# Causal depthwise convolution: one more channel chunk moved from VectorE taps to TensorE group matmuls, with the scratch layout and waits changed to match

A Trainium2 kernel in raw Bass, reviewed for correctness before it was run.

## The reference

~~~python
import jax, jax.numpy as jnp
from jax import lax
import numpy as np
D_MODEL = 1024
BATCH = 1
SEQ = 256
DEPTH = 2
N_MIXERS = 2
N_RET_LAYERS = (DEPTH + 1) // 2
N_CONV_LAYERS = DEPTH // 2
RET_HEADS = D_MODEL // 256
RET_QK_DIM = D_MODEL // RET_HEADS
RET_V_DIM = 2 * D_MODEL // RET_HEADS
RET_CHUNK = 128
ROPE_BASE = 10000.0
CONV_WIDTH = 31
FF_DIM = 7 * D_MODEL // 2
N_EXPERTS = 8
TOP_K = 2
EPS = 1e-6
kernel_name = "hybrid_retention_conformer_moe"
def rmsnorm(x, g):
    xf = x.astype(jnp.float32)
    y = xf * lax.rsqrt(jnp.mean(xf * xf, axis=-1, keepdims=True) + EPS) * g.astype(jnp.float32)
    return y.astype(x.dtype)
def rope(t, positions):
    half = t.shape[-1] // 2
    inv = ROPE_BASE ** (-jnp.arange(half, dtype=jnp.float32) / half)
    ang = positions.astype(jnp.float32)[..., None] * inv
    c = jnp.cos(ang)[:, :, None, :]
    s = jnp.sin(ang)[:, :, None, :]
    t1, t2 = t[..., :half], t[..., half:]
    return jnp.concatenate([t1 * c - t2 * s, t2 * c + t1 * s], axis=-1)
def chunkwise_retention(q, k, v):
    B, S, H, _ = q.shape
    C = RET_CHUNK
    N = S // C
    log_gamma = jnp.log1p(-(2.0 ** (-5.0 - jnp.arange(H, dtype=jnp.float32))))
    idx = jnp.arange(C, dtype=jnp.float32)
    rel = idx[:, None] - idx[None, :]
    decay = jnp.where(rel[None] >= 0,
                      jnp.exp(jnp.maximum(rel, 0.0)[None] * log_gamma[:, None, None]), 0.0)
    xi = jnp.exp((idx + 1.0)[None, :] * log_gamma[:, None])
    zeta = jnp.exp((C - 1.0 - idx)[None, :] * log_gamma[:, None])
    gamma_c = jnp.exp(C * log_gamma)
    def to_chunks(t):
        return t.reshape(B, N, C, H, t.shape[-1]).transpose(1, 0, 3, 2, 4)
    def step(state, inp):
        qc, kc, vc = inp
        scores = jnp.einsum('bhcd,bhmd->bhcm', qc, kc) * decay[None]
        intra = jnp.einsum('bhcm,bhmv->bhcv', scores, vc)
        cross = jnp.einsum('bhcd,bhdv->bhcv', qc, state) * xi[None, :, :, None]
        new_state = state * gamma_c[None, :, None, None] + jnp.einsum(
            'bhmd,bhmv->bhdv', kc * zeta[None, :, :, None], vc)
        return new_state, intra + cross
    state0 = jnp.zeros((B, H, q.shape[-1], v.shape[-1]), jnp.float32)
    _, out = lax.scan(step, state0, (to_chunks(q), to_chunks(k), to_chunks(v)))
    return out.transpose(1, 0, 3, 2, 4).reshape(B, S, H, v.shape[-1])
def retention_mixer(h, positions, w_in, w_out):
    B, S, _ = h.shape
    proj = h @ w_in
    qk_w = RET_HEADS * RET_QK_DIM
    v_w = RET_HEADS * RET_V_DIM
    q = proj[..., :qk_w]
    k = proj[..., qk_w:2 * qk_w]
    v = proj[..., 2 * qk_w:2 * qk_w + v_w]
    g = proj[..., 2 * qk_w + v_w:]
    q = rope(q.reshape(B, S, RET_HEADS, RET_QK_DIM).astype(jnp.float32), positions)
    k = rope(k.reshape(B, S, RET_HEADS, RET_QK_DIM).astype(jnp.float32), positions) * (RET_QK_DIM ** -0.5)
    v = v.reshape(B, S, RET_HEADS, RET_V_DIM).astype(jnp.float32)
    o = chunkwise_retention(q, k, v)
    mu = jnp.mean(o, axis=-1, keepdims=True)
    var = jnp.mean(jnp.square(o - mu), axis=-1, keepdims=True)
    o = ((o - mu) * lax.rsqrt(var + EPS)).reshape(B, S, v_w).astype(h.dtype)
    return (jax.nn.silu(g) * o) @ w_out
def conv_module(h, w_pw1, b_pw1, w_dw, b_dw, ln_g, ln_b, w_pw2, b_pw2):
    a = h @ w_pw1 + b_pw1
    u = a[..., :D_MODEL] * jax.nn.sigmoid(a[..., D_MODEL:])
    u = lax.conv_general_dilated(
        u, w_dw[:, None, :], window_strides=(1,), padding=[(CONV_WIDTH - 1, 0)],
        dimension_numbers=('NWC', 'WIO', 'NWC'), feature_group_count=D_MODEL) + b_dw
    uf = u.astype(jnp.float32)
    mu = jnp.mean(uf, axis=-1, keepdims=True)
    var = jnp.mean(jnp.square(uf - mu), axis=-1, keepdims=True)
    un = ((uf - mu) * lax.rsqrt(var + EPS) * ln_g.astype(jnp.float32) + ln_b.astype(jnp.float32)).astype(h.dtype)
    return jax.nn.silu(un) @ w_pw2 + b_pw2
def swiglu(h, w_gu, w_down):
    gu = h @ w_gu
    return (jax.nn.silu(gu[..., :FF_DIM]) * gu[..., FF_DIM:]) @ w_down
def moe_swiglu(h, w_router, w_gu, w_down):
    logits = (h @ w_router).astype(jnp.float32)
    top_vals, top_idx = lax.top_k(logits, TOP_K)
    gates = jax.nn.softmax(top_vals, axis=-1)
    comb = jnp.sum(jax.nn.one_hot(top_idx, N_EXPERTS, dtype=jnp.float32) * gates[..., None],
                   axis=-2).astype(h.dtype)
    y = jnp.zeros_like(h)
    for e in range(N_EXPERTS):
        y = y + comb[..., e:e + 1] * swiglu(h, w_gu[e], w_down[e])
    return y
def setup_inputs(seed: int = 0) -> dict:
    key = jax.random.key(seed)
    ks = jax.random.split(key, 20)
    f32 = jnp.float32
    D, F, E = D_MODEL, FF_DIM, N_EXPERTS
    ret_in = 2 * RET_HEADS * RET_QK_DIM + 2 * RET_HEADS * RET_V_DIM
    ret_v = RET_HEADS * RET_V_DIM
    def nrm(k, shape, fan_in):
        return jax.random.normal(k, shape, f32) * (fan_in ** -0.5)
    def gain(k, shape):
        return 1.0 + 0.02 * jax.random.normal(k, shape, f32)
    def bias(k, shape):
        return 0.02 * jax.random.normal(k, shape, f32)
    return {
        "x": jax.random.normal(ks[0], (BATCH, SEQ, D), f32),
        "positions": jnp.broadcast_to(jnp.arange(SEQ, dtype=jnp.int32)[None, :], (BATCH, SEQ)),
        "norm_mix_g": gain(ks[1], (DEPTH, D)),
        "norm_ffn_g": gain(ks[2], (DEPTH, D)),
        "final_norm_g": gain(ks[3], (D,)),
        "ret_w_in": nrm(ks[4], (N_RET_LAYERS, D, ret_in), D),
        "ret_w_out": nrm(ks[5], (N_RET_LAYERS, ret_v, D), ret_v),
        "conv_w_pw1": nrm(ks[6], (N_CONV_LAYERS, D, 2 * D), D),
        "conv_b_pw1": bias(ks[7], (N_CONV_LAYERS, 2 * D)),
        "conv_w_dw": nrm(ks[8], (N_CONV_LAYERS, CONV_WIDTH, D), CONV_WIDTH),
        "conv_b_dw": bias(ks[9], (N_CONV_LAYERS, D)),
        "conv_ln_g": gain(ks[10], (N_CONV_LAYERS, D)),
        "conv_ln_b": bias(ks[11], (N_CONV_LAYERS, D)),
        "conv_w_pw2": nrm(ks[12], (N_CONV_LAYERS, D, D), D),
        "conv_b_pw2": bias(ks[13], (N_CONV_LAYERS, D)),
        "ffn_w_gu": nrm(ks[14], (N_RET_LAYERS, D, 2 * F), D),
        "ffn_w_down": nrm(ks[15], (N_RET_LAYERS, F, D), F),
        "moe_w_router": nrm(ks[16], (N_CONV_LAYERS, D, E), D),
        "moe_w_gu": nrm(ks[17], (N_CONV_LAYERS, E, D, 2 * F), D),
        "moe_w_down": nrm(ks[18], (N_CONV_LAYERS, E, F, D), F),
    }
def reference(x, positions, norm_mix_g, norm_ffn_g, final_norm_g, ret_w_in, ret_w_out,
              conv_w_pw1, conv_b_pw1, conv_w_dw, conv_b_dw, conv_ln_g, conv_ln_b,
              conv_w_pw2, conv_b_pw2, ffn_w_gu, ffn_w_down, moe_w_router, moe_w_gu, moe_w_down):
    h = x
    for i in range(DEPTH):
        j = i // N_MIXERS
        hn = rmsnorm(h, norm_mix_g[i])
        if i % N_MIXERS == 0:
            h = h + retention_mixer(hn, positions, ret_w_in[j], ret_w_out[j])
        else:
            h = h + conv_module(hn, conv_w_pw1[j], conv_b_pw1[j], conv_w_dw[j], conv_b_dw[j],
                                conv_ln_g[j], conv_ln_b[j], conv_w_pw2[j], conv_b_pw2[j])
        hn = rmsnorm(h, norm_ffn_g[i])
        if i % 2 == 0:
            h = h + swiglu(hn, ffn_w_gu[j], ffn_w_down[j])
        else:
            h = h + moe_swiglu(hn, moe_w_router[j], moe_w_gu[j], moe_w_down[j])
    return rmsnorm(h, final_norm_g)
_drawn_inputs = setup_inputs
def setup_inputs(seed=0):
    import zlib
    import numpy as np
    out = dict(_drawn_inputs(seed))
    spreads = {}
    factors = {'final_norm_g': 9.07,
     'conv_b_pw1': 3.942,
     'conv_ln_g': 2.844,
     'conv_ln_b': 6.661,
     'conv_b_pw2': 4.827}
    for name, (base, spread) in spreads.items():
        noise = np.random.default_rng([zlib.crc32(name.encode()), seed]).standard_normal(out[name].shape)
        drawn = base * np.exp(spread * noise) if base else spread * noise
        out[name] = __import__('jax').numpy.asarray(drawn.astype(out[name].dtype))
    for name, factor in factors.items():
        out[name] = (out[name] * factor).astype(out[name].dtype)
    return out
~~~

## The kernel before

This version passed the check below.

Parts that the change does not touch are left out, as marked.

~~~python
import numpy as np
import concourse.bass as bass
from concourse import mybir
from contextlib import ExitStack
SEQ, D, P = 256, 1024, 128
TILES = SEQ // P
HEADS, DQK, DV = 4, 256, 512
FF, NE = 3584, 8
TAPS = 31
EPS = 1e-6
BANK = 512
DC = D // P
RAW, SPLIT = 6, 3
BLK = 2048
STEPS = FF // BANK
STEP_BLOCKS = 6
B_OUT = 2 * (6 * D // BANK)
B_FFN = B_OUT + 2 * D // 256
B_PW1 = B_FFN + STEPS * STEP_BLOCKS
B_PW2 = B_PW1 + 8
B_MOE = B_PW2 + 4
PAD = TAPS - 1
PHASE = (PAD + SEQ) // 2
FULL, HALF_FULL = 1, 2
FEW, WIDE = 3, 4
MOE_BLOCKS = STEPS * STEP_BLOCKS
HALF = P // 2
VECTOR_CHUNKS = 4
GROUPS = 2 * (DC - VECTOR_CHUNKS)
EARLY_GROUPS = 5
SHIFTS = (TAPS + 1) // 2
QUARTER = D // 4
SOLO, MAINS, SIDE = 3, 4, 7
B_MAIN = B_MOE + SOLO * MOE_BLOCKS
S_MAIN = STEPS + SOLO * STEPS
MIXED = 8
ROUND = STEPS + 2
def trunk(nc, x, positions, norm_mix_g, norm_ffn_g, final_norm_g, ret_w_in, ret_w_out, conv_w_pw1,
          conv_b_pw1, conv_w_dw, conv_b_dw, conv_ln_g, conv_ln_b, conv_w_pw2, conv_b_pw2, ffn_w_gu,
          ffn_w_down, moe_w_router, moe_w_gu, moe_w_down, c_mats, c_freq, c_decay, c_route, out):
    f32, f32r, i32 = mybir.dt.float32, mybir.dt.float32r, mybir.dt.int32
    ALU, ACT, AX = mybir.AluOpType, mybir.ActivationFunctionType, mybir.AxisListType
    ctx = ExitStack()
    with ctx:
        ctx.enter_context(nc.allow_non_contiguous_dma(reason="small vectors"))
        cursor = [(nc.sbuf_base + 63) // 64 * 64]
        def at(name, shape, dt, where=None):
            size = int(np.prod(shape[1:])) * 4
            off = cursor[0] if where is None else where
            if where is None:
                cursor[0] += (size + 63) // 64 * 64
            assert off + size <= nc.sbuf_usable_end, (name, off + size)
            return nc.alloc_sbuf_tensor_at(name, shape, dt, offset=off)
        raw = [at(f"raw{i}", [P, BLK], f32) for i in range(RAW)]
        whi = [at(f"whi{i}", [P, BLK], f32r) for i in range(SPLIT)]
        wlo = [at(f"wlo{i}", [P, BLK], f32r) for i in range(SPLIT)]
        res = at("res", [P, TILES, D], f32)
        z_at = cursor[0]
        z = at("z", [P, TILES, D], f32)
        xt_at = cursor[0]
        xx = at("xx", [P, DC, TILES, 2 * P], f32r)
        xh, xl, xmix = xx[:, :, :, 0:P], xx[:, :, :, P:2 * P], xx[:, :, :, HALF:HALF + P]
        gains_at = cursor[0]
        gains = at("gains", [P, 2, D], f32)
        mats = at("mats", [P, 6, P], f32)
        ident, earlier, ones, iota, fold, share = (mats[:, i, :] for i in range(6))
        small = at("small", [48, P], f32)
        smallT = at("smallT", [P, 48], f32)
        wdw = at("wdw", [124, 2, P], f32)
        wdwT = at("wdwT", [P, TAPS * DC], f32)
        ss = at("ss", [P, 2], f32)
        group_bias = at("group_bias", [P, GROUPS], f32, cursor[0] - 32)
        ms = at("ms", [P, 2], f32)
        rstd = at("rstd", [P, 2], f32)
        lnv = at("lnv", [P, 2, 2], f32)
        mhalf = at("mhalf", [P, 8], f32)
        stage_at = cursor[0]
        o_at = stage_at
        one_row = at("one_row", [1, P], f32, o_at)
        qk = at("qk", [P, 2, TILES, D], f32, o_at)
        o = at("o", [P, HEADS, TILES, DV], f32, o_at)
        qT = at("qT", [P, 2 * HEADS, SEQ], f32, xt_at)
        kT = at("kT", [P, 2 * HEADS, SEQ], f32, xt_at + 8192)
        oTl = at("oTl", [P, 16, SEQ], f32r, xt_at)
        v_at = o_at + 16384
        v = at("v", [P, HEADS, TILES, DV], f32, v_at)
        oTh = at("oTh", [P, 16, SEQ], f32r, v_at)
        sg = at("sg", [P, HEADS, TILES, DV], f32, v_at + 16384)
        r_at = v_at + 32768
        decay = at("decay", [P, HEADS, 384], f32, r_at)
        cs = at("cs", [P, 2, TILES, P], f32, r_at + 6144)
        ang = at("ang", [P, 3, TILES, P], f32, r_at + 8192)
        S = at("S", [P, 2, 384], f32, r_at + 8192)
        stat = at("stat", [P, 8, 6], f32, r_at + 11264)
        mv = at("mv", [P, 8, 2], f32, r_at + 11520)
        gr = at("gr", [P, 2, 8], f32, r_at + 11648)
        posi = at("posi", [P, TILES], i32, r_at + 11776)
        posf = at("posf", [P, TILES], f32, r_at + 11840)
        tmp = at("tmp", [P, 2, BANK], f32, r_at + 11904)
        freq = at("freq", [P, P], f32, r_at + 16000)
        hT = at("hT", [P, 4, TILES, 2 * P], f32r, stage_at)
        hTh, hTl, hTmix = hT[:, :, :, 0:P], hT[:, :, :, P:2 * P], hT[:, :, :, HALF:HALF + P]
        sgate = at("sgate", [P, TILES, BANK], f32, stage_at + 8192)
        hid = at("hid", [P, TILES, BANK], f32, stage_at + 12288)
        gate_in, up_in = sgate[:, 0, :], hid[:, 0, :]
        gateT = sgate[:, 1, 0:2 * P].rearrange("p (c n) -> p c n", c=4)
        hidT = hid[:, 1, 0:2 * P].rearrange("p (c n) -> p c n", c=4)
        gate_sum = sgate[:, 1, 2 * P:4 * P].rearrange("p (c n) -> p c n", c=4)
        up_sum = hid[:, 1, 2 * P:4 * P].rearrange("p (c n) -> p c n", c=4)
        conv_at = stage_at + 16384
        sig_tiles = [at("sig0", [P, 2, SEQ], f32, stage_at + 8192),
                     at("sig1", [P, 2, SEQ], f32, conv_at + 24576 + 16384)]
        y = at("y", [P, DC, SEQ], f32, z_at)
        sq = at("sq", [P, DC, SEQ], f32, conv_at + 8192)
        unread = at("unread", [P, TILES, D], f32, conv_at + 16384)
        unread3 = at("unread3", [P, TILES, D], f32, conv_at)
        uT = at("uT", [P, VECTOR_CHUNKS, PAD + SEQ], f32, stage_at + 10240)
        most_phases = at("most_phases", [P, GROUPS - 1, PHASE], f32, gains_at)
        last_phases = at("last_phases", [P, PHASE], f32, stage_at + 14816)
        phases = [most_phases[:, g, :] for g in range(GROUPS - 1)] + [last_phases[:, :]]
        group_taps = at("group_taps", [P, GROUPS, TAPS + 1], f32, conv_at + 46208)
        group_mats = [at(f"group_mats{g}", [P, SHIFTS * P], f32, where) for g, where in enumerate(
            [conv_at + 32768, conv_at, conv_at + 8192, conv_at + 16384, conv_at + 24576, stage_at, xt_at, xt_at + 8192])]
        bias2 = at("bias2", [P, D], f32, conv_at + 16384 + 9152 + 8192)
        warm = lnv[:, 0, :]
        diag = at("diag", [P, 8, P], f32, stage_at + 8192)
        hT32 = at("hT32", [P, DC, SEQ], f32, conv_at + 16384)
        m_at = conv_at + 24576
        yh = at("yh", [P, 2, D], f32r, m_at)
        yl = at("yl", [P, 2, D], f32r, m_at + 8192)
        spare = [at("spare0", [P, BLK], f32, m_at), at("spare1", [P, BLK], f32, conv_at + 8192),
                 at("spare2", [P, BLK], f32, m_at + 8192), at("spare3", [P, BLK], f32, conv_at + 16384)]
        ring = raw + spare
        onehot = at("onehot", [P, TILES, 2 * P], f32r, m_at + 16384)
        onehotT = at("onehotT", [P, 2, SEQ], f32r, m_at + 18432)
        identr = at("identr", [P, P], f32r, m_at + 20480)
        wr = at("wr", [P, DC, NE], f32, m_at + 20992)
        route = at("route", [P, NE * NE + 2 * NE], f32, m_at + 26048)
        perm = at("perm", [P, NE, NE], f32, m_at + 20992)
        sorted4 = at("sorted4", [P, 4, NE], f32, m_at + 21504)
        lg = at("lg", [P, TILES, NE], f32, m_at + 21504)
        srt = at("srt", [P, TILES, 8], f32, m_at + 21568)
        lgT = at("lgT", [NE, SEQ], f32, m_at + 21632)
        w64 = at("w64", [P, 2, TILES, 64], f32, m_at + 21632)
        rk = at("rk", [P, 8, TILES, NE], f32, m_at + 22656)
        tot = at("tot", [P, 4], f32, m_at + 23168)
        comb = at("comb", [P, TILES, NE + 1], f32, m_at + 23232)
        plan = at("plan", [P, 3, NE + 1], i32, m_at + 23360)
        planf = at("planf", [P, 6, NE], f32, m_at + 23488)
        slot = at("slot", [P, NE, 2 * TILES, 2], f32, m_at + 23680)
        zeros = at("zeros", [P, BANK], f32r, m_at + 24000)
        z_rows = nc.dram_tensor("z_rows", (SEQ + 1, D), f32, kind="Internal").ap()
        table = nc.dram_tensor("slot_table", (2 * NE * P, 1), f32, kind="Internal").ap()
        by_slot = table.rearrange("(p n) o -> p (n o)", p=P)
        xg = at("xg", [P, 4, D], f32, conv_at)
        fill = at("fill", [P, 2 * NE], f32, m_at + 21248)
        token = at("token", [P, 3], f32, m_at + 21312)
# ... lines 158 to 166 left out
        folded = at("folded", [P, NE, 2], f32, m_at + 22144)
        last_yh = at("last_yh", [P, D], f32r, conv_at + 8192)
        last_yl = at("last_yl", [P, D], f32r, conv_at + 12288)
        xb0 = at("xb0", [P, DC, 2 * P], f32r, conv_at + 16384)
        xb1 = at("xb1", [P, DC, 2 * P], f32r, z_at)
        acc = at("acc", [P, D], f32, m_at + 12288)
        side_hid = at("side_hid", [P, TILES, BANK], f32, conv_at + 4096)
        side_hT = at("side_hT", [P, 4, TILES, 2 * P], f32r, conv_at + 8192)
        side_onehot = at("side_onehot", [P, TILES, 2 * P], f32r, gains_at + 4096)
        side_onehotT = at("side_onehotT", [P, 2, SEQ], f32r, gains_at + 6144)
        X = [xx[:, :, 0, :], xx[:, :, 1, :], xb0, xb1]
        bank = [ctx.enter_context(nc.psum_tensor(f"bank{i}", [P, BANK], f32)) for i in range(8)]
        def sem(name):
            return ctx.enter_context(nc.semaphore(name))
        arrived = [sem(f"arrived{i}") for i in range(RAW)]
        spare_in = [sem(f"spare_in{i}") for i in range(len(spare))]
        hi_done = sem("hi_done")
        lo_done = sem("lo_done")
        pe_done = sem("pe_done")
        whi_read = sem("whi_read")
        L = {n: sem(f"ld_{n}") for n in ("x0", "x1", "pos", "gain0", "gain1", "gain2", "gain3", "gain4", "mats", "ident",
# ... lines 188 to 224 left out
        u_done = sem("u_done")
        early_mats = sem("early_mats")
        late_mats = sem("late_mats")
        phases_done = sem("phases_done")
        tap_done = sem("tap_done")
        tap_seq = sem("tap_seq")
        y_pe = sem("y_pe")
        pad_set = sem("pad_set")
        y_done = sem("y_done")
        mu_ps = sem("mu_ps")
        yc_done = sem("yc_done")
        sq_done = sem("sq_done")
# ... lines 237 to 308 left out
        QKT = [6, 7, 0, 1, 2, 3, 4, 5]
        OB = [0, 2, 0, 0]
        DOWN_R = [[bank[2], bank[3]], [bank[4], bank[5]]]
        DOWN = [[bank[4], bank[5]], [bank[6], bank[7]]]
# ... lines 313 to 316 left out
        SCAT = bank[4:8]
        SCAT_MAIN = [bank[1], bank[4], bank[3], bank[5]]
        ROWS_MAIN = [bank[0], bank[2]]
        SCAT_LAST = [bank[0], bank[2], bank[4], bank[5]]
        SIDE_BANKS = [bank[1], bank[3]]
        SIDE_DOWN = [[bank[6], bank[7]], [bank[1], bank[3]]]
        SCAT_SIDE = [bank[6], bank[7], bank[1], bank[3]]
        SIDE_ROWS = [b[:, :].rearrange("p (c t n) -> p c t n", c=2, t=2) for b in SCAT_SIDE]
        FIRST_RING = [(B_MOE + i) % RAW for i in range(RAW)] + [RAW + i for i in range(len(spare))]
        def home(block, six=0):
            turn_of = block - B_MOE
            if not isinstance(six, int) or not 0 <= turn_of < MOE_BLOCKS:
                return block % RAW
            return FIRST_RING[turn_of % (len(ring) if turn_of < MOE_BLOCKS - RAW else MOE_BLOCKS - RAW)]
        def user_before(block):
            return max((b for b in range(block) if home(b) == home(block)), default=-1)
# ... lines 333 to 343 left out
        PARTS = 3
# ... lines 345 to 364 left out
        def _(sp):
            for t in range(TILES):
                sp.dma_start(res[:, t, :], x[0, t * P:(t + 1) * P, :]).then_inc(L[f"x{t}"], 16)
            def load(base, src, six=0):
# ... lines 369 to 371 left out
                if before >= 0:
                    sp.wait_ge(lo_done, before + 1 + 6 * six)
                elif place == RAW:
                    sp.wait_ge(lnb_ps, 1)
                elif place == RAW + 2:
                    sp.wait_ge(lo_done, B_MOE + 1)
                elif place == RAW + 3:
                    sp.wait_ge(lgT_ps, TILES)
                dst = ring[place][:, :].rearrange("p (c n) -> p c n", c=src.shape[1])
# ... lines 381 to 385 left out
            for n in range(12):
                for half in range(2):
                    load(2 * n + half, cols(ret_w_in[0], half, n * BANK))
                if n == 0:
                    sp.dma_start(posi[:, :], positions[0].rearrange("(t p) -> p t", p=P)).then_inc(L["pos"], 16)
                    sp.dma_start(freq[:, :], c_freq.partition_broadcast(P)).then_inc(L["freq"], 16)
                    for i, w in enumerate((conv_b_dw, conv_ln_g, conv_ln_b)):
                        sp.dma_start(small[i * DC:(i + 1) * DC, :], w[0].rearrange("(c p) -> c p", p=P)).then_inc(L["small"], 16)
                    sp.dma_start(small[3 * DC:5 * DC, :], conv_b_pw1[0].rearrange("(c p) -> c p", p=P)).then_inc(L["small"], 16)
# ... lines 395 to 483 left out
        def _(pool):
# ... lines 485 to 500 left out
            pool.wait_ge(z_done, 12)
            for g in range(GROUPS):
                nc.gpsimd.memset(phases[g][:, 0:PAD // 2], 0.0).then_inc(pad_set, 1)
            nc.gpsimd.memset(zeros[:, :].bitcast(f32), 0.0).then_inc(moe_set, 1)
            nc.gpsimd.memset(onehotT[:, :, :].bitcast(f32), 0.0).then_inc(moe_set, 1)
# ... lines 506 to 600 left out
        def _(act):
# ... lines 602 to 648 left out
            for n in range(1, 12):
                hi(2 * n)
                hi(2 * n + 1)
                if n == 1:
                    act.wait_ge(small_ps, 1)
                    nc.scalar.activation(smallT[:, :], bank[4][:, 256:304], ACT.Copy).then_inc(small_sb, 1)
                    nc.scalar.activation(wdwT[:, :], bank[4][:, 0:248], ACT.Copy).then_inc(small_sb, 1)
                    act.wait_ge(ang_done, 1)
                    nc.scalar.activation(cs[:, 0, :, :], ang[:, 1, :, :], ACT.Sin).then_inc(trig_done, 1)
# ... lines 658 to 739 left out
            hi(B_PW1 - 2)
            hTh_evac(STEPS, TILES)
            hi(B_PW1 - 1)
            hi(B_PW1)
            squares(2)
            hi(B_PW1 + 1)
            xh_evac(2)
            act.dma_start(wr[:, :, :], moe_w_router[0].rearrange("(c p) e -> p c e", p=P)).then_inc(L["wr"], 16)
            act.dma_start(route[:, :], c_route.partition_broadcast(P)).then_inc(L["route"], 16)
            def gate_sigmoid(q):
                act.wait_ge(pe_done, B_PW1 + 2 * q + 2)
                for m in range(2):
                    c = 2 * q + m
                    nc.scalar.activation(sig(c), bank[pw1_bank(q) + 2 + m][:, 0:SEQ], ACT.Sigmoid,
                                         bias=smallT[:, 4 * DC + c:4 * DC + c + 1]).then_inc(sig_done, 1)
            def group_mat(g, shares=(0, TAPS + 1)):
                for j in range(*shares):
                    last = nc.scalar.activation(group_mats[g][:, j * HALF:(j + 1) * HALF], fold[:, 0:HALF], ACT.Copy,
                                                scale=group_taps[:, g, j:j + 1])
                if shares[1] == TAPS + 1:
                    last.then_inc(late_mats, 1)
            def split_phases(c):
                act.wait_ge(u_done, c + 1)
                act.wait_ge(pad_set, GROUPS + 1)
                for h in range(2):
                    g = 2 * (c - VECTOR_CHUNKS) + h
                    for r in range(2):
                        last = nc.scalar.activation(phases[g][r * HALF:(r + 1) * HALF, PAD // 2:PHASE],
                                                    y[h * HALF:(h + 1) * HALF, c, r:SEQ:2], ACT.Copy)
                last.then_inc(phases_done, 1)
            def tap_out(c):
                act.wait_ge(tap_done, 2 * (c - VECTOR_CHUNKS) + 2)
                for h in range(2):
                    g = 2 * (c - VECTOR_CHUNKS) + h
                    for part in range(2):
                        lanes = slice(part * HALF, (part + 1) * HALF)
                        last = nc.scalar.activation(y[h * HALF:(h + 1) * HALF, c, 1 - part:SEQ:2],
                                                    bank[c][lanes, h * P:(h + 1) * P], ACT.Identity,
                                                    bias=group_bias[lanes, g:g + 1])
                last.then_inc(y_pe, 1)
            hi(B_PW1 + 2)
            hi(B_PW1 + 3)
            hi(B_PW1 + 4)
            gate_sigmoid(0)
            act.wait_ge(early_mats, EARLY_GROUPS)
            group_mat(5, (0, 8))
            hi(B_PW1 + 5)
            group_mat(5, (8, 16))
            hi(B_PW1 + 6)
            gate_sigmoid(1)
            group_mat(5, (16, 24))
            hi(B_PW1 + 7)
            group_mat(5, (24, TAPS + 1))
            gate_sigmoid(2)
            hi(B_PW2)
            split_phases(4)
            split_phases(5)
            gate_sigmoid(3)
            group_mat(6)
            split_phases(6)
            split_phases(7)
            group_mat(7)
            tap_out(4)
            act.dma_start(bias2[:, :], conv_b_pw2[0].partition_broadcast(P)).then_inc(L["bias2"], 16)
            hi(B_PW2 + 1)
            tap_out(5)
            hi(B_PW2 + 2)
            tap_out(6)
            tap_out(7)
            act.dma_start(gains[:, 0, :], final_norm_g.partition_broadcast(P)).then_inc(L["gain4"], 16)
            nc.scalar.activation(warm[:, 0:1], smallT[:, 0:1], ACT.Silu)
            for c in range(DC):
                act.wait_ge(yc_done, c + 1)
                nc.scalar.activation(sq[:, c, :], y[:, c, :], ACT.Square).then_inc(sq_done, 1)
            for t in range(TILES):
                act.wait_ge(lnr_done, 1)
                nc.scalar.activation(diag[:, t, :], ident, ACT.Copy, scale=lnv[:, 1, t:t + 1]).then_inc(lnd_done, 1)
            for c in range(DC):
                act.wait_ge(yn_done, c + 1)
                own(nc.scalar.activation(y[:, c, :], y[:, c, :], ACT.Silu, bias=smallT[:, 2 * DC + c:2 * DC + c + 1],
                                         scale=smallT[:, DC + c:DC + c + 1]))
                nc.scalar.activation(xh[:, c, :, :], y[:, c, :].rearrange("p (t n) -> p t n", t=TILES), ACT.Copy).then_inc(vh_done, 1)
            hi(B_PW2 + 3)
            hi(B_MOE)
            hi(B_MOE + 1)
            for t in range(TILES):
                if t == 0:
                    squares(3, (0,))
                act.wait_ge(zT_done, 12 + 2 * t + 1)
                nc.scalar.activation(hT32[:, 0:4, t * P:(t + 1) * P],
                                     bank[2 * t][:, :].rearrange("p (c n) -> p c n", c=4), ACT.Copy).then_inc(hT32_done, 1)
            squares(3, (1,))
            for t in range(TILES):
                act.wait_ge(lgT_ps, t + 1)
                nc.scalar.activation(lgT[:, t * P:(t + 1) * P], bank[4 + t][0:NE, 0:P], ACT.Copy).then_inc(lgT_done, 1)
# ... lines 835 to 841 left out
            nc.scalar.activation(rk[:, 0, :, :], rk[:, 7, :, :], ACT.Exp).then_inc(ex_done, 1)
            nc.scalar.activation(warm[:, 0:1], smallT[:, 0:1], ACT.Silu)
            act.wait_ge(zn_done, 2)
            for t in range(TILES):
# ... lines 846 to 1114 left out
            for q in range(4):
                for t, xb in enumerate((xb0, xb1)):
                    nc.scalar.activation(xb[:, 2 * q:2 * q + 2, 0:P], SIDE_ROWS[q][:, :, t, :],
                                         ACT.Copy).then_inc(side_xh_done, 1)
# ... lines 1119 to 1146 left out
        def _(dve):
# ... lines 1148 to 1204 left out
            MAGIC = 12582912.0
# ... lines 1206 to 1213 left out
            PI = 3.1415925
# ... lines 1215 to 1347 left out
                dve.wait_ge(hTh_done, s)
                for t in range(tiles):
                    last = nc.vector.tensor_tensor(hTl[:, :, t, :], bank[2 + t][:, :].rearrange("p (c n) -> p c n", c=4),
                                                   hTh[:, :, t, :].bitcast(f32), ALU.subtract)
                last.then_inc(hTl_done, 1)
            def step(base, s, six):
                lo(base, six)
                lo(base + 1, six)
                hTl_evac(s, TILES)
                for b in range(2, 6):
                    lo(base + b, six)
                hidden_scaled(s, base + 4 + 6 * six)
            def vl(c):
                dve.wait_ge(vh_done, c + 1)
                nc.vector.tensor_tensor(xl[:, c, :, :], y[:, c, :].rearrange("p (t n) -> p t n", t=TILES),
                                        xh[:, c, :, :].bitcast(f32), ALU.subtract).then_inc(vl_done, 1)
            for b in range(2, 6):
                lo(B_FFN + b)
                if b == 4:
                    hidden_scaled(0, B_FFN + 4)
            def group_tables():
                for h in range(2):
                    of = slice(h * HALF, (h + 1) * HALF)
                    for r in range(2):
                        lanes = slice(r * HALF, (r + 1) * HALF)
                        nc.vector.tensor_copy(
                            group_taps[lanes, h:GROUPS:2, 1 - r:TAPS + 1 - r],
                            wdwT[of, :].rearrange("p (k c) -> p c k", c=DC)[:, VECTOR_CHUNKS:DC, :])
                        nc.vector.tensor_copy(group_bias[lanes, h:GROUPS:2], smallT[of, VECTOR_CHUNKS:DC])
                nc.vector.memset(group_taps[0:HALF, :, 0:1], 0.0)
                own(nc.vector.memset(group_taps[HALF:P, :, TAPS:TAPS + 1], 0.0))
            def early_mat(g):
                nc.vector.tensor_tensor(group_mats[g][:, :].rearrange("p (j n) -> p j n", n=HALF),
                                        fold[:, 0:HALF].unsqueeze(1).to_broadcast([P, TAPS + 1, HALF]),
                                        group_taps[:, g, :].unsqueeze(2).to_broadcast([P, TAPS + 1, HALF]),
                                        ALU.mult).then_inc(early_mats, 1)
            dve.wait_ge(pe_done, B_FFN)
            group_tables()
            early_mat(0)
            hTl_evac(1, TILES)
            for b in range(6, 10):
                lo(B_FFN + b)
                early_mat(b - 5)
            hidden_scaled(1, B_FFN + 8)
            with dve.Fori(0, STEPS - 2) as i:
                step(B_FFN + 10, i + 2, i)
            lo(B_PW1 - 2)
            hTl_evac(STEPS, TILES)
            lo(B_PW1 - 1)
            lo(B_PW1)
            residual(2, B_PW1)
            xl_evac(2)
            for b in range(1, 4):
                lo(B_PW1 + b)
            dve.wait_ge(small_sb, 2)
            dve.wait_ge(pad_set, 1)
            def glu(q):
                for m in range(2):
                    c = 2 * q + m
                    dve.wait_ge(sig_done, c + 1)
                    u = uT[:, c, PAD:PAD + SEQ] if c < VECTOR_CHUNKS else y[:, c, :]
                    nc.vector.scalar_tensor_tensor(u, bank[pw1_bank(q) + m][:, 0:SEQ],
                                                   smallT[:, 3 * DC + c:3 * DC + c + 1], sig(c),
                                                   ALU.add, ALU.mult).then_inc(u_done, 1)
            done = [0] * VECTOR_CHUNKS
            count = [0]
            def tap(c, k):
                if k:
                    dve.wait_ge(tap_seq, done[c])
                else:
                    dve.wait_ge(u_done, c + 1)
                w = wdwT[:, k * DC + c:k * DC + c + 1]
                if k == 0:
                    ins = nc.vector.tensor_scalar(y[:, c, :], uT[:, c, 0:SEQ], w, smallT[:, c:c + 1], ALU.mult, ALU.add)
                else:
                    ins = nc.vector.scalar_tensor_tensor(y[:, c, :], uT[:, c, k:k + SEQ], w, y[:, c, :], ALU.mult, ALU.add)
                ins.then_inc(tap_seq, 1)
                count[0] += 1
                done[c] = count[0]
            glu(0)
            lo(B_PW1 + 4)
            for k in range(7):
                if k == 4:
                    lo(B_PW1 + 5)
                tap(0, k)
                tap(1, k)
            glu(1)
            lo(B_PW1 + 6)
            for k in range(5):
                if k == 3:
                    lo(B_PW1 + 7)
                tap(0, 7 + k)
                tap(2, k)
                tap(1, 7 + k)
                tap(3, k)
            glu(2)
            for k in range(8):
                tap(0, 12 + k)
                tap(1, 12 + k)
                tap(2, 5 + k)
            glu(3)
            for k in range(11):
                tap(0, 20 + k)
                tap(1, 20 + k)
                if k < 1:
                    tap(2, 13)
                else:
                    tap(3, 4 + k)
            for k in range(16):
                tap(2, 14 + k)
                tap(3, 15 + k)
            tap(2, 30)
            lo(B_PW2)
            dve.wait_ge(L["wr"], 16)
            nc.vector.tensor_tensor(wr[:, :, :], wr[:, :, :], smallT[:, 5 * DC:6 * DC].unsqueeze(2).to_broadcast([P, DC, NE]),
                                    ALU.mult).then_inc(wr_done, 1)
            dve.wait_ge(mu_ps, 1)
            for c in range(DC):
                nc.vector.tensor_tensor(y[:, c, :], y[:, c, :], bank[0][:, 0:SEQ], ALU.subtract).then_inc(yc_done, 1)
            dve.wait_ge(var_ps, 1)
            for t in range(TILES):
                last = nc.vector.tensor_scalar(lnv[:, 0, t:t + 1], bank[1 + t][:, 0:1], EPS, None, ALU.add)
            last.then_inc(var_sb, 1)
            dve.wait_ge(lnb_ps, 1)
            for c in range(DC):
                nc.vector.tensor_tensor(y[:, c, :], y[:, c, :], bank[3][:, 0:SEQ], ALU.mult).then_inc(yn_done, 1)
                if c >= 2:
                    vl(c - 2)
                if c in (4, 6):
                    lo(B_PW2 + c // 2 - 1)
            for c in range(DC - 2, DC):
                vl(c)
            lo(B_PW2 + 3)
            dve.wait_ge(L["bias2"], 16)
            for t in range(TILES):
                last = nc.vector.tensor_tensor(res[:, t, :], res[:, t, :], bias2[:, :], ALU.add)
            own(last)
# ... lines 1485 to 1880 left out
            for q in range(4):
                dve.wait_ge(side_xh_done, 2 * q + 2)
                for t, xb in enumerate((xb0, xb1)):
                    last = nc.vector.tensor_tensor(xb[:, 2 * q:2 * q + 2, P:2 * P], SIDE_ROWS[q][:, :, t, :],
                                                   xb[:, 2 * q:2 * q + 2, 0:P].bitcast(f32), ALU.subtract)
# ... lines 1886 to 1926 left out
        def _(pe):
# ... lines 1928 to 2095 left out
            def values(h):
                pe.wait_ge(s_sb, h + 1)
                if h == 0:
                    pe.wait_ge(qTc, 2)
                    pe.wait_ge(kTc, 2)
                elif h == 1:
                    pe.wait_ge(qTc, 3)
                    pe.wait_ge(kTc, 3)
                elif h == 2:
                    pe.wait_ge(o_free, 2)
                else:
# ... lines 2107 to 2146 left out
            for r in range(5, 8):
                project(r)
            def chunk_turn(t, kind, banks=bank[2:4], of=hid):
                for c in range(4):
                    dst, src = banks[t][:, c * P:(c + 1) * P], of[:, t, c * P:(c + 1) * P]
                    if kind == HALF_FULL:
                        last = nc.tensor.matmul(dst, src, fold, start=True, stop=True)
# ... lines 2154 to 2217 left out
                for m in range(4):
                    for c in range(4):
                        kc, wh = 4 * half + c, whi[base % SPLIT][:, c * BANK + m * P:c * BANK + (m + 1) * P]
                        nc.tensor.matmul(acc[m], wh, xh[:, kc, :, :], start=kc == 0, stop=False)
                if base == B_PW1:
                    pe.wait_ge(xl_done, 12)
                for m in range(4):
                    for c in range(4):
                        kc, wh = 4 * half + c, whi[base % SPLIT][:, c * BANK + m * P:c * BANK + (m + 1) * P]
                        last = nc.tensor.matmul(acc[m], wh, xl[:, kc, :, :], start=False, stop=False)
                last.then_inc(whi_read, 1)
                pe.wait_ge(lo_done, base + 1)
                for m in range(4):
                    for c in range(4):
                        kc, wl = 4 * half + c, wlo[base % SPLIT][:, c * BANK + m * P:c * BANK + (m + 1) * P]
                        last = nc.tensor.matmul(acc[m], wl, xh[:, kc, :, :], start=False, stop=kc == DC - 1)
                last.then_inc(pe_done, 1)
            for q in range(4):
                if q >= 2:
                    pe.wait_ge(u_done, 2 * q - 2)
                for half in range(2):
                    channels(q, half)
            def mean_sum(c, first, last):
                return nc.tensor.matmul(bank[0][:, 0:SEQ], share, y[:, c, :], start=first, stop=last)
            for g in range(GROUPS):
                c, h = VECTOR_CHUNKS + g // 2, g % 2
                pe.wait_ge(phases_done, g // 2 + 1)
                if g < EARLY_GROUPS:
                    pe.wait_ge(early_mats, g + 1)
                else:
                    pe.wait_ge(late_mats, g - EARLY_GROUPS + 1)
                for m in range(SHIFTS):
                    last = nc.tensor.matmul(bank[c][:, h * P:(h + 1) * P], group_mats[g][:, m * P:(m + 1) * P],
                                            phases[g][:, m:m + P], start=m == 0, stop=m == SHIFTS - 1)
                last.then_inc(tap_done, 1)
            pe.wait_ge(u_done, 8)
            pe.wait_ge(tap_seq, 91)
            mean_sum(0, True, False)
            mean_sum(1, False, False)
            for n in range(DC - VECTOR_CHUNKS):
                pe.wait_ge(y_pe, n + 1)
                mean_sum(VECTOR_CHUNKS + n, False, False)
            pe.wait_ge(tap_seq, TAPS * VECTOR_CHUNKS)
            mean_sum(2, False, False)
            mean_sum(3, False, True).then_inc(mu_ps, 1)
            for c in range(DC):
                pe.wait_ge(sq_done, c + 1)
                for t in range(TILES):
                    last = nc.tensor.matmul(bank[1 + t][:, 0:1], sq[:, c, t * P:(t + 1) * P], share[:, 0:1],
                                            start=c == 0, stop=c == DC - 1)
            last.then_inc(var_ps, 1)
            for t in range(TILES):
                pe.wait_ge(lnd_done, t + 1)
                last = nc.tensor.matmul(bank[3][:, t * P:(t + 1) * P], ones, diag[:, t, :], start=True, stop=True)
            last.then_inc(lnb_ps, 1)
            for r in range(4):
                base = B_PW2 + r
                pe.wait_ge(hi_done, base + 1)
                for c in range(2):
                    kc = 2 * r + c
                    for part, ready in ((xh, vh_done), (xl, vl_done)):
                        pe.wait_ge(ready, kc + 1)
                        for t in range(TILES):
                            for n in range(2):
                                last = nc.tensor.matmul(DOWN[t][n][:, :], part[:, kc, t, :],
                                                        whi[base % SPLIT][:, c * D + n * BANK:c * D + (n + 1) * BANK],
                                                        start=kc == 0 and ready is vh_done, stop=False)
                last.then_inc(whi_read, 1)
                pe.wait_ge(lo_done, base + 1)
                for t in range(TILES):
# ... lines 2288 to 2532 left out
            def mixed_steps(i, w, need, side_need, first=False):
                six, n = ROUND * i + 4 * w, 2 * i + w + 1
                for k in range(3):
# ... lines 2536 to 2548 left out
                    if k == 0:
                        pe.wait_ge(tile1_free, n)
                        pe.wait_ge(ohT_done, i + SOLO + 1)
                    elif k == 1:
                        if first:
                            pe.wait_ge(side_xl_done, 1)
# ... lines 2555 to 2657 left out
INPUTS = ["x", "positions", "norm_mix_g", "norm_ffn_g", "final_norm_g", "ret_w_in", "ret_w_out", "conv_w_pw1",
          "conv_b_pw1", "conv_w_dw", "conv_b_dw", "conv_ln_g", "conv_ln_b", "conv_w_pw2", "conv_b_pw2", "ffn_w_gu",
          "ffn_w_down", "moe_w_router", "moe_w_gu", "moe_w_down"]
def kernel(**inputs):
# ... lines 2662 to 2665 left out
    for name, a in [(n, inputs[n]) for n in INPUTS] + list(constants().items()):
        a = np.ascontiguousarray(a)
        arrays[f"in_{name}"] = a
        args.append(nc.dram_tensor(f"in_{name}", a.shape, mybir.dt.from_np(a.dtype), kind="ExternalInput").ap())
    args.append(nc.dram_tensor("out_h", (1, SEQ, D), mybir.dt.float32, kind="ExternalOutput").ap())
# ... lines 2671 to 2674 left out
~~~

## The change

The depthwise convolution splits its eight channel chunks between VectorE, which does one multiply-add per tap, and TensorE, which multiplies phase-split inputs by banded group matrices. The change moves chunk 3 to TensorE, so VectorE runs 93 taps instead of 124 and TensorE runs ten groups instead of eight. Groups 8 and 9 reuse the matrix buffers of groups 0 and 1, which VectorE rebuilds once `tap_done` shows that those groups have finished. Phases, taps and bias tables are laid out again for ten groups, and the mean sum takes the chunks in the new order.

~~~diff
--- before.py
+++ after.py
@@ -24,9 +24,10 @@
 FULL, HALF_FULL = 1, 2
 FEW, WIDE = 3, 4
 MOE_BLOCKS = STEPS * STEP_BLOCKS
 HALF = P // 2
-VECTOR_CHUNKS = 4
+VECTOR_CHUNKS = 3
+PE_CHUNKS = [4, 5, 6, 7, 3]
 GROUPS = 2 * (DC - VECTOR_CHUNKS)
 EARLY_GROUPS = 5
 SHIFTS = (TAPS + 1) // 2
 QUARTER = D // 4
@@ -68,9 +69,8 @@
         smallT = at("smallT", [P, 48], f32)
         wdw = at("wdw", [124, 2, P], f32)
         wdwT = at("wdwT", [P, TAPS * DC], f32)
         ss = at("ss", [P, 2], f32)
-        group_bias = at("group_bias", [P, GROUPS], f32, cursor[0] - 32)
         ms = at("ms", [P, 2], f32)
         rstd = at("rstd", [P, 2], f32)
         lnv = at("lnv", [P, 2, 2], f32)
         mhalf = at("mhalf", [P, 8], f32)
@@ -114,14 +114,16 @@
         sq = at("sq", [P, DC, SEQ], f32, conv_at + 8192)
         unread = at("unread", [P, TILES, D], f32, conv_at + 16384)
         unread3 = at("unread3", [P, TILES, D], f32, conv_at)
         uT = at("uT", [P, VECTOR_CHUNKS, PAD + SEQ], f32, stage_at + 10240)
-        most_phases = at("most_phases", [P, GROUPS - 1, PHASE], f32, gains_at)
-        last_phases = at("last_phases", [P, PHASE], f32, stage_at + 14816)
-        phases = [most_phases[:, g, :] for g in range(GROUPS - 1)] + [last_phases[:, :]]
-        group_taps = at("group_taps", [P, GROUPS, TAPS + 1], f32, conv_at + 46208)
+        most_phases = at("most_phases", [P, 7, PHASE], f32, gains_at)
+        last_phases = at("last_phases", [P, 3, PHASE], f32, stage_at + 13696)
+        phases = [most_phases[:, g, :] for g in range(7)] + [last_phases[:, g, :] for g in range(3)]
+        group_taps = at("group_taps", [P, GROUPS, TAPS + 1], f32, conv_at + 45952)
+        group_bias = at("group_bias", [P, GROUPS], f32, conv_at + 45056)
         group_mats = [at(f"group_mats{g}", [P, SHIFTS * P], f32, where) for g, where in enumerate(
             [conv_at + 32768, conv_at, conv_at + 8192, conv_at + 16384, conv_at + 24576, stage_at, xt_at, xt_at + 8192])]
+        group_mats += group_mats[0:2]
         bias2 = at("bias2", [P, D], f32, conv_at + 16384 + 9152 + 8192)
         warm = lnv[:, 0, :]
         diag = at("diag", [P, 8, P], f32, stage_at + 8192)
         hT32 = at("hT32", [P, DC, SEQ], f32, conv_at + 16384)
@@ -761,17 +763,17 @@
             def split_phases(c):
                 act.wait_ge(u_done, c + 1)
                 act.wait_ge(pad_set, GROUPS + 1)
                 for h in range(2):
-                    g = 2 * (c - VECTOR_CHUNKS) + h
+                    g = 2 * PE_CHUNKS.index(c) + h
                     for r in range(2):
                         last = nc.scalar.activation(phases[g][r * HALF:(r + 1) * HALF, PAD // 2:PHASE],
                                                     y[h * HALF:(h + 1) * HALF, c, r:SEQ:2], ACT.Copy)
                 last.then_inc(phases_done, 1)
             def tap_out(c):
-                act.wait_ge(tap_done, 2 * (c - VECTOR_CHUNKS) + 2)
+                act.wait_ge(tap_done, 2 * PE_CHUNKS.index(c) + 2)
                 for h in range(2):
-                    g = 2 * (c - VECTOR_CHUNKS) + h
+                    g = 2 * PE_CHUNKS.index(c) + h
                     for part in range(2):
                         lanes = slice(part * HALF, (part + 1) * HALF)
                         last = nc.scalar.activation(y[h * HALF:(h + 1) * HALF, c, 1 - part:SEQ:2],
                                                     bank[c][lanes, h * P:(h + 1) * P], ACT.Identity,
@@ -798,15 +800,17 @@
             group_mat(6)
             split_phases(6)
             split_phases(7)
             group_mat(7)
+            split_phases(3)
             tap_out(4)
             act.dma_start(bias2[:, :], conv_b_pw2[0].partition_broadcast(P)).then_inc(L["bias2"], 16)
             hi(B_PW2 + 1)
             tap_out(5)
             hi(B_PW2 + 2)
             tap_out(6)
             tap_out(7)
+            tap_out(3)
             act.dma_start(gains[:, 0, :], final_norm_g.partition_broadcast(P)).then_inc(L["gain4"], 16)
             nc.scalar.activation(warm[:, 0:1], smallT[:, 0:1], ACT.Silu)
             for c in range(DC):
                 act.wait_ge(yc_done, c + 1)
@@ -1369,12 +1373,13 @@
                 for h in range(2):
                     of = slice(h * HALF, (h + 1) * HALF)
                     for r in range(2):
                         lanes = slice(r * HALF, (r + 1) * HALF)
-                        nc.vector.tensor_copy(
-                            group_taps[lanes, h:GROUPS:2, 1 - r:TAPS + 1 - r],
-                            wdwT[of, :].rearrange("p (k c) -> p c k", c=DC)[:, VECTOR_CHUNKS:DC, :])
-                        nc.vector.tensor_copy(group_bias[lanes, h:GROUPS:2], smallT[of, VECTOR_CHUNKS:DC])
+                        taps_of = wdwT[of, :].rearrange("p (k c) -> p c k", c=DC)
+                        nc.vector.tensor_copy(group_taps[lanes, h:8:2, 1 - r:TAPS + 1 - r], taps_of[:, 4:DC, :])
+                        nc.vector.tensor_copy(group_taps[lanes, 8 + h, 1 - r:TAPS + 1 - r], taps_of[:, 3, :])
+                        nc.vector.tensor_copy(group_bias[lanes, h:8:2], smallT[of, 4:DC])
+                        nc.vector.tensor_copy(group_bias[lanes, 8 + h:9 + h], smallT[of, 3:4])
                 nc.vector.memset(group_taps[0:HALF, :, 0:1], 0.0)
                 own(nc.vector.memset(group_taps[HALF:P, :, TAPS:TAPS + 1], 0.0))
             def early_mat(g):
                 nc.vector.tensor_tensor(group_mats[g][:, :].rearrange("p (j n) -> p j n", n=HALF),
@@ -1438,9 +1443,8 @@
                     lo(B_PW1 + 7)
                 tap(0, 7 + k)
                 tap(2, k)
                 tap(1, 7 + k)
-                tap(3, k)
             glu(2)
             for k in range(8):
                 tap(0, 12 + k)
                 tap(1, 12 + k)
@@ -1448,16 +1452,14 @@
             glu(3)
             for k in range(11):
                 tap(0, 20 + k)
                 tap(1, 20 + k)
-                if k < 1:
-                    tap(2, 13)
-                else:
-                    tap(3, 4 + k)
-            for k in range(16):
-                tap(2, 14 + k)
-                tap(3, 15 + k)
-            tap(2, 30)
+                tap(2, 13 + k)
+                if k in (7, 10):
+                    dve.wait_ge(tap_done, 1 if k == 7 else 2)
+                    early_mat(8 if k == 7 else 9)
+            for k in range(24, TAPS):
+                tap(2, k)
             lo(B_PW2)
             dve.wait_ge(L["wr"], 16)
             nc.vector.tensor_tensor(wr[:, :, :], wr[:, :, :], smallT[:, 5 * DC:6 * DC].unsqueeze(2).to_broadcast([P, DC, NE]),
                                     ALU.mult).then_inc(wr_done, 1)
@@ -2239,28 +2241,28 @@
                     channels(q, half)
             def mean_sum(c, first, last):
                 return nc.tensor.matmul(bank[0][:, 0:SEQ], share, y[:, c, :], start=first, stop=last)
             for g in range(GROUPS):
-                c, h = VECTOR_CHUNKS + g // 2, g % 2
+                c, h = PE_CHUNKS[g // 2], g % 2
                 pe.wait_ge(phases_done, g // 2 + 1)
                 if g < EARLY_GROUPS:
                     pe.wait_ge(early_mats, g + 1)
+                elif g < 8:
+                    pe.wait_ge(late_mats, g - EARLY_GROUPS + 1)
                 else:
-                    pe.wait_ge(late_mats, g - EARLY_GROUPS + 1)
+                    pe.wait_ge(early_mats, EARLY_GROUPS + g - 7)
                 for m in range(SHIFTS):
                     last = nc.tensor.matmul(bank[c][:, h * P:(h + 1) * P], group_mats[g][:, m * P:(m + 1) * P],
                                             phases[g][:, m:m + P], start=m == 0, stop=m == SHIFTS - 1)
                 last.then_inc(tap_done, 1)
             pe.wait_ge(u_done, 8)
-            pe.wait_ge(tap_seq, 91)
-            mean_sum(0, True, False)
-            mean_sum(1, False, False)
-            for n in range(DC - VECTOR_CHUNKS):
+            pe.wait_ge(tap_seq, TAPS * VECTOR_CHUNKS)
+            for c in range(VECTOR_CHUNKS):
+                mean_sum(c, c == 0, False)
+            for n, c in enumerate(PE_CHUNKS):
                 pe.wait_ge(y_pe, n + 1)
-                mean_sum(VECTOR_CHUNKS + n, False, False)
-            pe.wait_ge(tap_seq, TAPS * VECTOR_CHUNKS)
-            mean_sum(2, False, False)
-            mean_sum(3, False, True).then_inc(mu_ps, 1)
+                last = mean_sum(c, False, n == len(PE_CHUNKS) - 1)
+            last.then_inc(mu_ps, 1)
             for c in range(DC):
                 pe.wait_ge(sq_done, c + 1)
                 for t in range(TILES):
                     last = nc.tensor.matmul(bank[1 + t][:, 0:1], sq[:, c, t * P:(t + 1) * P], share[:, 0:1],
~~~

## The check

The check is the build for the chip, then a run in the instruction-level simulator with its race detector on. The run must end, and the outputs must be finite and agree with the reference within bounds. The ways it can end:

A. it passes
B. a data race: two accesses to the same memory (SBUF, PSUM or DRAM) that nothing orders, a PSUM bank conflict among them
C. a semaphore race: a wait that different increments can meet, or an increment or clear that is not ordered with a wait and can change what the wait sees
D. deadlock or hang: instructions wait on each other for ever, whether the build finds the cycle, the simulator stops, or the run times out
E. NaN or inf turns up in an output or on the way
F. wrong values: finite, but they differ from the reference by more than the check allows
G. a read of memory that was never written or still holds another tile's data, or an access out of bounds
H. the build refuses the kernel: no space, an operand or instruction that the hardware rules do not allow, or a check of the builder such as low-precision accumulation
I. the chip stops the program with an error

## The review, before the run

**Reused matrix buffers (least trust).** `group_mats += group_mats[0:2]` places groups 8 and 9 at `conv_at + 32768` and `conv_at`. Each matrix takes SHIFTS·P·4 = 16·128·4 = 8192 bytes, so group 8 occupies `conv_at + 32768` to `conv_at + 40960`.

Against group 0 the reuse is ordered. VectorE waits `tap_done` ≥ 1 before `early_mat(8)` and ≥ 2 before `early_mat(9)`. PE waits `early_mats` ≥ 5 + g − 7, which is 6 and 7, and there are 5 + 2 = 7 increments.

Another tenant uses the same bytes. `bias2 = at("bias2", [P, D], f32, conv_at + 16384 + 9152 + 8192)` starts at `conv_at + 33728` and ends at `conv_at + 37824`, wholly inside group 8's matrix. The change does not move it.

ScalarE still issues `act.dma_start(bias2[:, :], ...)` right after `tap_out(4)`, which waits only `tap_done` ≥ 2. That was sufficient when the buffer died with group 0. Now three accesses meet there:
- VectorE's `early_mat(8)` writes the buffer after `tap_done` ≥ 1.
- PE reads it for group 8 after `phases_done` ≥ 5 and `early_mats` ≥ 6.
- The bias DMA writes it after `tap_done` ≥ 2.

The DMA's issuer waits for neither `early_mats` ≥ 6 nor `tap_done` ≥ 9 before issuing. `early_mat(8)` and group 8's matmuls do not wait for `L["bias2"]`; VectorE takes that wait much later, before adding to `res`. So DMA write against VectorE write, and DMA write against PE read, are both unordered. Values would suffer as well: either group 8 multiplies by bias numbers or `bias2` holds matrix entries. The race detector should report first.

**`group_bias` at `conv_at + 45056`.** This equals `m_at + 20480`, the start of `identr`. The table is written at `pe_done` ≥ B_FFN and read until `tap_out(3)`. The writer of `identr` is not shown, so if it runs early this would be a second race. `onehotT` ends exactly at `conv_at + 45056` and `wr` starts 512 bytes later, so neither overlaps.

**`group_taps`.** It occupies 1280 bytes from `conv_at + 45952` to 47232, the same end as before. `token` ends below it at 45900. Its older overlap with the retention `tmp` is of the kind the earlier version already had.

**Phases.** `uT` is now 3·286·4 = 3432 bytes and ends at `stage_at + 13672`. `last_phases` takes 1716 bytes from 13696 to 15412, below `conv_at`. `most_phases` is 7·572 = 4004 bytes, inside `gains[:, 0, :]`. The `gain4` load now follows `tap_out(3)`, so every group has read its phases first.

**Semaphore counts.**
- `pad_set`: ten phase memsets plus the one earlier increment meet `GROUPS + 1` = 11.
- `phases_done` reaches 5 and PE waits at most 5.
- `late_mats`: groups 5 to 7 wait 1 to 3.
- `tap_done` reaches 10, and `tap_out(3)` waits 2·4 + 2 = 10.
- Chunks 0 and 1 take 7+5+8+11 = 31 taps; chunk 2 takes 5+8+11+7 = 31; `tap_seq` reaches 93 = TAPS·3.

**Bank 3.** Groups 8 and 9 write it only after `split_phases(3)`, which follows `split_phases(7)` and its wait for `u_done` ≥ 8, so the projection readers are done. `tap_out(3)` reads after `tap_done` ≥ 10. The later broadcast into bank 3 follows through `lnd_done`.

**Deadlock.** VectorE's wait on `tap_done` comes after `glu(3)`. ScalarE and PE can therefore reach groups 0 and 1 without further VectorE work. No cycle was found.

**Layout and order.** `PE_CHUNKS.index(c)` matches the table fill: groups 0–7 are chunks 4–7 and groups 8–9 are chunk 3. `glu` writes chunk 3 into `y`, and `tap_out` overwrites it only after its phases are split. `mean_sum` starts at c = 0, stops at chunk 3, and follows the `tap_out` order.

Chances: A 4%, B 86%, C 1%, D 2%, E 1%, F 4%, G 1%, H 1%, I 0%.

Forecast: B

## The result

The version failed with a data race.

~~~text
RaceCondition: Single-core race (core 0)
WRITE(bias2_117) without proper synchronization with prior op WRITE(group_mats0_109) which is DVE instruction #345, but this WRITE is only synchronized with DVE instructions through #320. The current op is SDMA packets on HWDGE queue of Activation (qActDynamicHW) engines 0,1,2,3,4,5,6,7,8,9,10,11,12,13,14,15 (#9 on engine 0).
Prior Instruction I-5197 : DVE TensorTensor wait:S[tap_done]>=1 out=[dt.float32@group_mats0_109_set:[[2048, 128], [1, 2048]]] in=[dt.float32@mats_65_set+512:[[768, 128], [0, 32], [1, 64]], dt.float32@group_taps_107_set+256:[[320, 128], [1, 32], [0, 64]]] op=AluOpType.mult  update:S[early_mats]++1
Current Instruction I-2018 : ACT DMACopy out=[dt.float32@bias2_117_set:[[1024, 128], [1, 1024]]] in=[dt.float32@in_conv_b_pw2_set:[[0, 128], [1, 1024]]] queue=qActDynamicHW mode=Copy oob_is_err=True cce_op=AluOpType.bypass single_packet=False ant_dge_precooked=True  update:S[ld_bias2]+=16
Prior Instruction Traceback:
  File
~~~

## The repair

A later version passed the same check. Against the failing version:

~~~diff
--- before.py
+++ after.py
@@ -797,25 +797,25 @@
             split_phases(4)
             split_phases(5)
             gate_sigmoid(3)
             group_mat(6)
             split_phases(6)
             split_phases(7)
             group_mat(7)
             split_phases(3)
             tap_out(4)
-            act.dma_start(bias2[:, :], conv_b_pw2[0].partition_broadcast(P)).then_inc(L["bias2"], 16)
             hi(B_PW2 + 1)
             tap_out(5)
             hi(B_PW2 + 2)
             tap_out(6)
             tap_out(7)
             tap_out(3)
+            act.dma_start(bias2[:, :], conv_b_pw2[0].partition_broadcast(P)).then_inc(L["bias2"], 16)
             act.dma_start(gains[:, 0, :], final_norm_g.partition_broadcast(P)).then_inc(L["gain4"], 16)
             nc.scalar.activation(warm[:, 0:1], smallT[:, 0:1], ACT.Silu)
             for c in range(DC):
                 act.wait_ge(yc_done, c + 1)
                 nc.scalar.activation(sq[:, c, :], y[:, c, :], ACT.Square).then_inc(sq_done, 1)
             for t in range(TILES):
                 act.wait_ge(lnr_done, 1)
                 nc.scalar.activation(diag[:, t, :], ident, ACT.Copy, scale=lnv[:, 1, t:t + 1]).then_inc(lnd_done, 1)
             for c in range(DC):
~~~

## Which parts matter

Each of these was run through the same check:

- only the part of the repair at lines 806 to 806 (from `act.dma_start(bias2[:, :], conv_b_pw2[0].partition_broadcast(P)).then_`) of the failing version: deadlocked ("DeadlockException: Deadlock detected! / simulate(): machine quiescent with 49 timeline(s) still parked — deadlock: /   core 0 I-1286: parked on SemWait { wait: SyncWait { sync_type: semaphore, id: 132, ant_name: Some("ms_done"), wait_mode: sem_ge_imm, wait_value: Some(7), wait_reg: None }, receive_overhead_ns: 35 }")
- only the part of the repair at lines 813 to 813 (from `act.dma_start(gains[:, 0, :], final_norm_g.partition_broadcast(P)).the`) of the failing version: failed with a data race, as before

## Why

**The overlap.** `group_mats += group_mats[0:2]` gives group 8 the buffer of group 0, at `conv_at + 32768`. One matrix is 16 × 128 × 4 = 8192 bytes, so it ends at `conv_at + 40960`.

The line `bias2 = at("bias2", [P, D], f32, conv_at + 16384 + 9152 + 8192)` places `bias2` from `conv_at + 33728` to `conv_at + 37824`. That is wholly inside the matrix. Both layouts share this placement; the change gave the bytes a second life as a matrix.

**Why it was safe before.** `tap_out(4)` waited `tap_done` ≥ 2, so groups 0 and 1 had finished when ScalarE issued the bias DMA. Nothing used the buffer of group 0 as a matrix afterwards.

**Why it races now.** VectorE writes the buffer again with `early_mat(8)`, behind `dve.wait_ge(tap_done, 1 if k == 7 else 2)` and the 24 taps that follow `glu(3)`. ScalarE still issues the DMA straight after `tap_out(4)`. No wait on ScalarE before that point implies that `early_mat(8)` has run.

The message agrees in detail:
- The prior operation reads `group_taps` from element 256 with rows of 320. At 32 elements per group that is g = 8. It waits `S[tap_done]>=1` and increments `early_mats`.
- The DMA is ordered after VectorE only through #320, and the prior write is #345.
- After the last `glu(3)` instruction come k = 0 to 7 with three taps each, 24 in all, and then `early_mat(8)` as the 25th. So #320 fits the last increment of `glu(3)`, which ScalarE waits for with `u_done` ≥ 8 in `split_phases(7)`. This mapping is counted from the code; the tool does not name #320.

PE's read of the matrix for group 8 is unordered against the DMA for the same reason. The tool stopped at the first pair, so that second pair is not run separately.

**The repair.** It is a move of one line. After `tap_out(3)` the DMA stands behind `act.wait_ge(tap_done, 2 * PE_CHUNKS.index(c) + 2)`, which is 10. PE makes that tenth increment after group 9. Group 8 runs before it on PE and waits `early_mats` ≥ 6, which is the increment of `early_mat(8)`.

So both the VectorE write and the PE reads come before the DMA. This is a true ordering, a cure and not a silencing of the check.

**The parts.** Adding the later DMA alone left the early one in place, and the race stayed. Deleting the early DMA alone ended in deadlock. In that version no visible line increments `L["bias2"]`.

In code order VectorE waits `dve.wait_ge(L["bias2"], 16)` after `lo(B_PW2 + 3)` and before it adds `bias2` to `res`. It can then never pass. The printed waiter, on `ms_done` ≥ 7, and the line that would raise `ms_done` are in lines left out. That this wait hangs downstream of VectorE is therefore an inference.

Both halves are needed. The place of `group_bias`, the phases and the wait counts of the change stayed as they were, and the repaired version passed.

**Not settled.** The message names VectorE's write as the prior operation and the DMA's write as the current one. It does not show whether group 8's matmuls had read the matrix by then, nor what values the output would have had.

## On a chip

It could do harm: a DMA landing after `early_mat(8)` but before group 8's matmuls replaces 1024 of the matrix's 2048 floats per partition with bias values, and one landing before `early_mat(8)` leaves matrix entries to be added to `res`; a landing after group 8's matmuls have read those bytes gives the right result. This rests on the code and on the Trainium skill's "Trainium Architecture — The Big Picture", which says that engines run in parallel, are ordered only by semaphores, and that unsynchronised access to the same memory is a real hazard. Not run on a chip.

## The review in hindsight

The review was right in letter and cause. The deciding step was asking who else owns the reused buffer: it put `bias2` at `conv_at + 33728` to `conv_at + 37824`, inside group 8's matrix. It then noticed that the issuing wait, `tap_done` ≥ 2, was "sufficient when the buffer died with group 0". It also found the reuse by groups 0 and 8 ordered, so the fault was left with the third tenant, and the tool named exactly the DMA write against the VectorE write.

One flaw: "Values would suffer as well: either group 8 multiplies by bias numbers or `bias2` holds matrix entries" leaves out the third order, in which the DMA lands after group 8 and both uses are correct. Wrong values were possible, not certain.

The suspicion about `group_bias` over `identr` was kept open because that writer is left out above; the repaired version passed with `group_bias` unmoved.

## What to carry to other kernels

When a change gives a hand-placed buffer a second life, list every tensor whose byte range overlaps it, not only the earlier user of the same name. For each such neighbour, recompute what its wait proves: a count that meant "the last use is over" may now mean only "the first use is over". Here the cure was to move the DMA behind the last user's completion count; deleting the early one without the later one ended in deadlock, and adding the later one without deleting the early one left the race.
